# A change to a kernel

A Trainium2 kernel in Tile for eight cores. Each change is traced through the code before it is run; then its result is given, and at the end why.

## The inputs

From the reference program:

~~~python
D_MODEL = 1024
BATCH = 1
SEQ = 512
DEPTH = 2
GRID_W = 64
HEAD_DIM = 64
EPS = 1e-6
NA_HEADS = 6
NA_WIN_H = 8
NA_WIN_W = 16
A_WIDTH = NA_HEADS * HEAD_DIM
MLA_HEADS = 6
MLA_Q_RANK = 256
MLA_KV_RANK = 128
MLA_NOPE = 64
MLA_ROPE = 32
MLA_QK = MLA_NOPE + MLA_ROPE
MLA_V = 64
B_WIDTH = MLA_HEADS * MLA_V
ROPE_THETA = 10000.0
Q_BLOCK = 128
CONV_GROUPS = 4
CONV_CH = CONV_GROUPS * HEAD_DIM
CONV_W = 3
C_WIDTH = CONV_CH
D_MIX = A_WIDTH + B_WIDTH + C_WIDTH
IN_SIZES = (A_WIDTH, A_WIDTH, A_WIDTH, MLA_Q_RANK, MLA_KV_RANK, MLA_ROPE, C_WIDTH, C_WIDTH, C_WIDTH)
IN_COLS = sum(IN_SIZES)
N_EXPERTS = 16
EXPERT_FF = 1024
CAPACITY_FACTOR = 2
kernel_name = 'hybrid_natten_mla_shortconv_ec_moe'
_drawn_inputs = setup_float32
def setup_float32(seed: int = 0) -> dict:
    key = jax.random.key(0)
    ks = jax.random.split(key, 22)
    f32 = jnp.float32
    def nrm(k, shape, scale):
        return jax.random.normal(k, shape, f32) * scale
    def gain(k, shape):
        return 1.0 + 0.05 * jax.random.normal(k, shape, f32)
    res_scale = (2 * DEPTH) ** -0.5
    return {
        'x': nrm(ks[0], (BATCH, SEQ, D_MODEL), 1.0),
        'norm_mix': gain(ks[1], (DEPTH, D_MODEL)),
        'w_in': nrm(ks[2], (DEPTH, D_MODEL, IN_COLS), D_MODEL ** -0.5),
        'q_norm_a': gain(ks[3], (DEPTH, HEAD_DIM)),
        'k_norm_a': gain(ks[4], (DEPTH, HEAD_DIM)),
        'rpb': nrm(ks[5], (DEPTH, NA_HEADS, 2 * NA_WIN_H - 1, 2 * NA_WIN_W - 1), 0.1),
        'cq_norm': gain(ks[6], (DEPTH, MLA_Q_RANK)),
        'w_uq': nrm(ks[7], (DEPTH, MLA_Q_RANK, MLA_HEADS * MLA_QK), MLA_Q_RANK ** -0.5),
        'ckv_norm': gain(ks[8], (DEPTH, MLA_KV_RANK)),
        'w_ukv': nrm(ks[9], (DEPTH, MLA_KV_RANK, MLA_HEADS * (MLA_NOPE + MLA_V)), MLA_KV_RANK ** -0.5),
        'q_norm_b': gain(ks[10], (DEPTH, MLA_QK)),
        'k_norm_b': gain(ks[11], (DEPTH, MLA_QK)),
        'conv_w': nrm(ks[12], (DEPTH, CONV_W, CONV_CH), CONV_W ** -0.5),
        'out_norm': gain(ks[13], (DEPTH, D_MIX)),
        'w_out': nrm(ks[14], (DEPTH, D_MIX, D_MODEL), D_MIX ** -0.5 * res_scale),
        'norm_ffn': gain(ks[15], (DEPTH, D_MODEL)),
        'w_router': nrm(ks[16], (DEPTH, D_MODEL, N_EXPERTS), D_MODEL ** -0.5),
        'b_router': nrm(ks[17], (DEPTH, N_EXPERTS), 0.01),
        'w_gate': nrm(ks[18], (DEPTH, N_EXPERTS, D_MODEL, EXPERT_FF), D_MODEL ** -0.5),
        'w_up': nrm(ks[19], (DEPTH, N_EXPERTS, D_MODEL, EXPERT_FF), D_MODEL ** -0.5),
        'w_down': nrm(ks[20], (DEPTH, N_EXPERTS, EXPERT_FF, D_MODEL), EXPERT_FF ** -0.5),
    }
def setup_float32(seed=0):
    import zlib
    import numpy as np
    out = dict(_drawn_inputs(seed))
    spreads = {}
    factors = {'b_router': 22.387}
    for name, (base, spread) in spreads.items():
        noise = np.random.default_rng([zlib.crc32(name.encode()), seed]).standard_normal(out[name].shape)
        drawn = base * np.exp(spread * noise) if base else spread * noise
        out[name] = jnp.asarray(drawn.astype(out[name].dtype))
    for name, factor in factors.items():
        out[name] = (out[name] * factor).astype(out[name].dtype)
    return out
def setup_inputs():
    return {k: jnp.asarray(v).astype(jnp.bfloat16) for k, v in setup_float32(0).items()}
~~~

## The kernel

This version passes the check below. Parts that the changes do not touch are left out, as marked.

~~~python
import ml_dtypes
import numpy as np
import concourse.bass as bass
from concourse import mybir
F32 = mybir.dt.float32
BF = mybir.dt.bfloat16
ALU = mybir.AluOpType
AF = mybir.ActivationFunctionType
AX = mybir.AxisListType
ALL = ("core_a", "core_b", "hbm")
GROUPS = [list(range(8))]
NEG = -30000.0
EPS = 1e-6
NRING = 12
def input_shard_spec():
    s = (None, ALL, None, None)
    return {"w_gate": s, "w_up": s, "w_down": s, "conv_w": (None, None, ALL)}
def _consts():
    bfd = ml_dtypes.bfloat16
    p = np.arange(128)
    hi, lo = p // 64, p % 64
    ident = np.eye(128, dtype=np.float32)
# ... lines 23 to 32 left out
    J = (lo[:, None] == lo[None, :]).astype(np.float32)
    R = np.arange(8)
# ... lines 35 to 43 left out
    T = np.arange(4)[None, :] * 128 + p[:, None]
# ... lines 45 to 54 left out
def bc(ap, n):
    return ap.unsqueeze(len(ap.shape)).to_broadcast(list(ap.shape) + [n])
def kernel(tc, ins, outs):
    nc = tc.nc
    V, A, G, SP = nc.vector, nc.scalar, nc.gpsimd, nc.sync
# ... lines 60 to 66 left out
    hd = pid % 6
    def dap(name, off, dims):
        return bass.AP(ins[name], off, dims)
    def sync_dep(a, b):
        tc.add_manual_dep(a.ins, b.ins.name, mybir.DependencyInfo(mybir.DependencyClass.Sync, mybir.DependencyReason.DATA), reason="pace")
    with tc.sbuf_pool(name="sb", bufs=1) as sb, tc.sbuf_pool(name="wk", bufs=2) as wk, tc.sbuf_pool(name="f2p", bufs=4) as f2p, tc.sbuf_pool(name="rg", bufs=NRING) as rg, tc.psum_pool(name="pp", bufs=7) as pp, tc.psum_pool(name="pw", bufs=1) as pw:
        def ps(dt=F32):
            return pp.tile([128, 512 if dt == F32 else 1024], dt, name="ps", tag="ps")
        def f2(name):
            return f2p.tile([128, 512], F32, name=name, tag="f2")
        stream = []
        depth = [2]
        def wdma(out, in_):
            d = SP.dma_start(out=out, in_=in_)
            stream.append(d)
            if len(stream) > depth[0]:
                sync_dep(d, stream[-1 - depth[0]])
            return d
        ring = {}
# ... lines 86 to 90 left out
        nxt = [0]
        def load_conv(l, w, gate=None):
            src = ins["w_in"][l].rearrange("(k p) c -> p k c", p=128)
            depth[0] = 3
            for t in range(3):
                d = wdma(w[:, :, 192 + t * 32:224 + t * 32], src[:, :, bass.ds(pid * 32 + (1568 + t * 256), 32)])
                if gate is not None:
                    sync_dep(d, gate)
            depth[0] = 2
        def load_unit(u):
            w = rg.tile([128, 8, 512], BF, name="ring", tag="ring")
# ... lines 102 to 118 left out
            elif u[0] == "w_down":
                src = ins["w_down"][l, u[2]].rearrange("(k p) f -> p k f", p=128)
                for dh in range(2):
                    o = dh * 512 + u[3] * 256
                    ds.append(wdma(w[:, :, dh * 256:dh * 256 + 256], src[:, :, o:o + 256]))
            else:
                src = ins[u[0]][l, u[2]].rearrange("(k p) f -> p k f", p=128)
                for q in range(2):
                    ds.append(wdma(w[:, 4 * q:4 * q + 4, :], src[:, 4 * q:4 * q + 4, u[3] * 512:u[3] * 512 + 512]))
            ring[u] = w
            return ds
        def prefetch(n, gate=None):
            for _ in range(n):
                if nxt[0] < len(units):
                    ds = load_unit(units[nxt[0]])
                    if gate is not None:
                        for d in ds[:4]:
                            sync_dep(d, gate)
                        gate = None
                    nxt[0] += 1
        A.preload_act_table_set("natural_log_exp_and_others")
        xb = sb.tile([128, 512], BF, name="xb")
        xv = ins["x"][0].rearrange("(r n c) (h f) -> n h c r f", r=8, n=8, c=8, h=2)
        cf = sb.tile([128, cf_np.shape[1]], F32, name="cf")
        grow = sb.tile([128, 2, 2, 512], BF, name="grow")
        cbf = sb.tile([128, cbf_np.shape[1]], BF, name="cbf")
        A.dma_start(out=xb[0:64, :], in_=xv[bass.ds(pid, 1), 0].squeeze(0))
        A.dma_start(out=xb[64:128, :], in_=xv[bass.ds(pid, 1), 1].squeeze(0))
        SP.dma_start(out=cf[:], in_=cf_d[:, :])
        for h in range(2):
            gd = SP.dma_start(out=grow[h * 64:(h + 1) * 64, 0], in_=dap("norm_mix", h * 512, [[0, 64], [1024, 2], [1, 512]]))
        gd = A.dma_start(out=cbf[:], in_=cbf_d[:, :])
        prm = sb.tile([32, 128], BF, name="prm")
        V.memset(prm[:], 0.0)
        prefetch(1)
        w16 = sb.tile([8, 2, 6, 248], BF, name="w16", tag="bigB")
        for l in range(2):
            SP.dma_start(out=w16[:, l], in_=dap("rpb", l * 2790, [[31, 8], [465, 6], [1, 248]]))
        oneh = sb.tile([8, 56], BF, name="oneh")
        SP.dma_start(out=oneh[:], in_=oneh_d[:, :])
        prefetch(1, gd)
        prc = sb.tile([6, 128], BF, name="prc")
        pq = sb.tile([128, 6], F32, name="pq")
        G.dma_start(out=prc[0:4, :], in_=ins["cq_norm"][:, :].rearrange("l (h p) -> (l h) p", p=128))
        G.dma_start(out=prc[4:6, :], in_=ins["ckv_norm"][:, :])
        wuq_b = sb.tile([128, 2, 2, 96], BF, name="wuq_b")
        for l in range(2):
            G.dma_start(out=wuq_b[:, l], in_=ins["w_uq"][l].rearrange("(k p) c -> p k c", p=128)[:, :, bass.ds(hd * 96, 96)])
        wukv = sb.tile([128, 2, 128], BF, name="wukv")
        G.dma_start(out=wukv[:], in_=ins["w_ukv"][:, :, bass.ds(hd * 128, 128)].rearrange("l p c -> p l c"))
        for i, nm in enumerate(("q_norm_a", "k_norm_a", "q_norm_b", "k_norm_b")):
            G.dma_start(out=prm[6 + 2 * i:8 + 2 * i, 0:96 if i > 1 else 64], in_=ins[nm][:, :])
        rot = f2("rot")
        ropg = sb.tile([128, 2, 2, 32], BF, name="ropg")
        mask = sb.tile([128, 4, 32], BF, name="mask", tag="mask")
        prg = sb.tile([12, 128], BF, name="prg")
        def mid_params(gate):
            d = A.dma_start(out=prm[14:20, 0:32], in_=ins["conv_w"][:, :, :].rearrange("l t c -> (l t) c"))
            sync_dep(d, gate)
            A.dma_start(out=prm[20:24, :], in_=dap("out_norm", 768, [[1024, 2], [128, 2], [1, 128]]))
            d = SP.dma_start(out=rot[:, 0:256].rearrange("p (b c) -> p b c", b=4), in_=rot_d[:, :, :])
            sync_dep(d, gate)
            for i, nm in enumerate(("q_norm_b", "k_norm_b")):
                SP.dma_start(out=ropg[:, i], in_=dap(nm, 64, [[0, 128], [96, 2], [1, 32]]))
            SP.dma_start(out=mask[:], in_=mask_d[:, :, :])
        brow = sb.tile([128, 2, 16], BF, name="brow")
        wr = sb.tile([128, 2, 8, 16], BF, name="wr")
        idxrow = f2("idxrow")
        def late_params():
            G.tensor_copy(identf, ident)
            G.tensor_tensor(out=I2, in0=ident[:, 0:64], in1=ident[:, 64:128], op=ALU.add)
            for e in range(2):
                G.tensor_copy(M[e][e * 64:e * 64 + 64, :], J[e * 64:e * 64 + 64, :])
            for l in range(2):
                for z in range(2):
                    G.dma_start(out=prg[6 * l:6 * l + 6, z * 64:z * 64 + 64], in_=dap("out_norm", l * 1024 + z * 384, [[64, 6], [1, 64]]))
            G.dma_start(out=brow[:], in_=dap("b_router", 0, [[0, 128], [16, 2], [1, 16]]))
            for l in range(2):
                G.dma_start(out=wr[:, l], in_=ins["w_router"][l].rearrange("(k p) e -> p k e", p=128))
            for h in range(2):
                G.dma_start(out=grow[h * 64:(h + 1) * 64, 1], in_=dap("norm_ffn", h * 512, [[0, 64], [1024, 2], [1, 512]]))
        J = cf[:, 0:128]
        neps, sqn, e1, e64, e96, e256, e384, ec1 = (cf[:, 128 + i:129 + i] for i in range(8))
        idxcol = cf[:, 136:144]
        kc = cf[:, 144:176]
        ident = cbf[:, 0:128]
        iota = cbf[:, 128:192]
        krsel = cbf[0:32, 192:256]
        cg = sb.tile([128, 704], F32, name="cg")
        identf = cg[:, 0:128]
        BO = cg[:, 128:256]
        M = [cg[:, 256:384], cg[:, 384:512]]
        I2 = cg[:, 512:576]
        onesf = cg[:, 576:704]
        V.memset(cg[:, 128:512], 0.0)
        V.memset(onesf, 1.0)
        for h in range(2):
            V.memset(BO[h * 64:h * 64 + 64, h * 64:h * 64 + 64], 1.0)
        x = sb.tile([128, 512], F32, name="x")
        def allgather(out_ap, in_ap, pat, key="repeat"):
            with tc.collective(replica_groups=GROUPS, shared_outs=[out_ap], sems=1) as cc:
                inc = cc.remote_dma_broadcast_einops(out_ap, in_ap, remote_sem=cc.sems[0], **{key: pat})
                cc.wait_inc(cc.sems[0], inc if isinstance(inc, int) else 16, acquire=[out_ap])
        def rsq(out, in_, bias, scale=1.0):
            A.activation(out, in_, AF.Ln, bias=bias, scale=scale)
            return A.activation(out, out, AF.Exp, scale=-0.5)
        wps = pw.tile([128, 512], F32, name="warm")
# ... lines 226 to 230 left out
            def matmul(*a, **k):
                lastpe[0] = nc.tensor.matmul(*a, **k)
                return lastpe[0]
            @staticmethod
            def transpose(*a, **k):
                lastpe[0] = nc.tensor.transpose(*a, **k)
                return lastpe[0]
        T = PE
        def warm(n, after=None):
            with tc.issue_after(lastpe[0].ins):
                for i in range(n):
                    w = nc.tensor.matmul(wps[:], lhsT=ident, rhs=grow[:, 0].rearrange("p l f -> p (l f)")[:, 0:512], start=True, stop=True)
                    if after is not None and i == 0:
                        sync_dep(w, after)
            lastpe[0] = w
        def norm(gi, l, x):
            junk = wk.tile([128, 512], BF, name="junk", tag="junk")
            ss = wk.tile([128, 2], F32, name="ss", tag="ss")
            p = ps()
            np_ = 2 if (gi == 0 and l) else 1
            for h in range(np_):
                o = slice(h * 512 // np_, (h + 1) * 512 // np_)
# ... lines 253 to 256 left out
            r = wk.tile([128, 1], F32, name="r", tag="r")
            rsq(r[:], p[:, 0:1], e1)
            hn = sb.tile([128, 512], BF, name="hn", tag="hn")
            V.scalar_tensor_tensor(out=hn[:], in0=x[:], scalar=r[:], in1=grow[:, gi, l, :], op0=ALU.mult, op1=ALU.mult)
            pt = ps(BF)
            for c in range(4):
                T.transpose(pt[:, c * 128:(c + 1) * 128], hn[:, c * 128:(c + 1) * 128], ident)
            hT = sb.tile([128, 4, 128], BF, name="hT", tag="hT")
# ... lines 265 to 267 left out
        def softmax(S, n, lsum, j):
            nm = wk.tile([128, 1], F32, name="nm", tag="nm")
            V.tensor_reduce(out=nm[:], in_=S[:, 0:n], axis=AX.X, op=ALU.max, negate=True)
            P = wk.tile([128, 512], BF, name="P", tag="P", bufs=3)
            lastexp[0] = A.activation(P[:, 0:n], S[:, 0:n], AF.Exp, bias=nm[:], accum_out=lsum[:, j:j + 1])
            return P
        X = sb.tile([128, 256], BF, name="Xc")
        V.memset(X[64:128, 0:128], 0.0)
        kTa = sb.tile([64, 640], BF, name="kTa")
        V.memset(kTa[:, 0:64], 0.0)
        V.memset(kTa[:, 576:640], 0.0)
        vx = sb.tile([128, 4, 64], BF, name="vx")
        V.memset(vx[0:64, 3], 0.0)
        V.memset(vx[64:128, 0], 0.0)
        up = sb.tile([32, 528], BF, name="up")
        V.memset(up[:, 0:1], 0.0)
        V.memset(up[:, 527:528], 0.0)
        pc = sb.tile([128, 32], F32, name="pc")
        pg = sb.tile([128, 12], F32, name="pg")
        gka = sb.tile([64, 2], F32, name="gka")
        gkb = sb.tile([96, 2], F32, name="gkb")
        gcv = sb.tile([128, 4], F32, name="gcv")
        dgw = sb.tile([32, 6, 32], BF, name="dgw")
        bob = sb.tile([128, 128], BF, name="bob")
        oneb = sb.tile([128, 128], BF, name="oneb")
        nind = sb.tile([128, 2], BF, name="nind")
# ... lines 294 to 299 left out
        rope = sb.tile([128, 2, 2, 4, 64], F32, name="rope")
        wuq = sb.tile([128, 2, 2, 128], BF, name="wuq")
        w16t = sb.tile([8, 2, 47, 8], BF, name="w16t")
        V.memset(w16t[:], 0.0)
        biasM = sb.tile([128, 2, 4, 256], BF, name="biasM")
        tau = sb.tile([128, 8, 512], BF, name="tau")
        def derive_a():
            pt = ps(BF)
            T.transpose(pt[:, 0:6], prc[:], ident[0:6, 0:6])
            V.tensor_copy(pq[:], pt[:, 0:6])
            for l in range(2):
                for k in range(2):
                    A.activation(wuq[:, l, k, 0:96], wuq_b[:, l, k, :], AF.Copy, scale=pq[:, 2 * l + k:2 * l + k + 1])
                A.activation(wukv[:, l], wukv[:, l], AF.Copy, scale=pq[:, 4 + l:5 + l])
            wq4 = wuq[:].rearrange("p l k c -> p (l k) c")
            V.tensor_copy(wq4[:, :, 96:112], wq4[:, :, 80:96])
            V.tensor_copy(wq4[:, :, 112:128], wq4[:, :, 64:80])
        def derive_b():
            pt = ps(BF)
            T.transpose(pt[:, 0:32], prm[:], ident[0:32, 0:32])
            V.tensor_copy(pc[:], pt[:, 0:32])
            V.tensor_tensor(out=gka[:], in0=pc[0:64, 6:8], in1=pc[0:64, 8:10], op=ALU.mult)
            V.tensor_scalar(out=gka[:], in0=gka[:], scalar1=8.0, scalar2=None, op0=ALU.mult)
            V.memset(gkb[:], 96.0 ** 0.5)
            V.tensor_tensor(out=gkb[0:64, :], in0=pc[0:64, 10:12], in1=pc[0:64, 12:14], op=ALU.mult)
            V.tensor_scalar(out=gkb[0:64, :], in0=gkb[0:64, :], scalar1=96.0 ** 0.5, scalar2=None, op0=ALU.mult)
            V.tensor_scalar(out=gcv[:], in0=pc[:, 20:24], scalar1=16.0, scalar2=None, op0=ALU.mult)
            for t in range(3):
                G.tensor_tensor(out=dgw[:, t], in0=ident[0:32, 0:32], in1=pc[0:32, 14 + t:15 + t].to_broadcast([32, 32]), op=ALU.mult)
        def derive_rope(E, l):
            rv = rot[:, 0:256].rearrange("p (b c) -> p b c", b=4)
            if True:
                for i in range(2):
                    for o0, o1, i0, i1 in ((0, 32, 0, 32), (32, 48, 16, 32), (48, 64, 0, 16)):
                        E.tensor_tensor(out=rope[:, i, l, :, o0:o1], in0=rv[:, :, o0:o1], in1=ropg[:, i, l, i0:i1].unsqueeze(1).to_broadcast([128, 4, i1 - i0]), op=ALU.mult)
        def derive_c():
            pt = ps(BF)
            T.transpose(pt[:, 0:12], prg[:], ident[0:12, 0:12])
            V.tensor_scalar(out=pg[:], in0=pt[:, 0:12], scalar1=384.0 ** 0.5, scalar2=None, op0=ALU.mult)
        def derive_d():
            for t in range(3, 6):
                G.tensor_tensor(out=dgw[:, t], in0=ident[0:32, 0:32], in1=pc[0:32, 14 + t:15 + t].to_broadcast([32, 32]), op=ALU.mult)
        def derive_w(l):
            return V.tensor_copy(w16t[:, l, 8:39], w16[:, l, bass.ds(hd, 1), :].squeeze(1).rearrange("p (k o) -> p o k", k=8))
        def derive_bias(l):
            pb = ps()
            for i in range(4):
                for g in range(4):
                    c = 4 * g + i
                    T.matmul(pb[32 * g:32 * g + 32, 0:256], lhsT=oneh[:, 24 - 8 * i:56 - 8 * i], rhs=w16t[:, l, 15 - c:47 - c, :].rearrange("p o k -> p (o k)"), start=(i == 0), stop=(i == 3), tile_position=(0, 32 * g))
            return pb
        def derive_mask(l, pb, bs=range(4)):
            for b in bs:
                V.tensor_tensor(out=biasM[:, l, b].rearrange("p (k r) -> p k r", r=8), in0=bc(mask[:, b], 8), in1=pb[:, 0:256].rearrange("p (k r) -> p k r", r=8), op=ALU.add)
        def derive_tau(R0, R1):
            if R0 == 0:
                V.scalar_tensor_tensor(out=idxrow[:].rearrange("p (c r) -> p c r", r=8), in0=iota[:, 0:8].unsqueeze(1).to_broadcast([128, 64, 8]), scalar=64.0, in1=bc(iota, 8), op0=ALU.mult, op1=ALU.add)
            for R in range(R0, R1):
                V.tensor_scalar(out=tau[:, R, :], in0=idxrow[:], scalar1=idxcol[:, R:R + 1], scalar2=-1e-36, op0=ALU.is_lt, op1=ALU.mult)
        for l in range(2):
            wl, wn = ring["lat", l], ring["na", l]
            hn, hT = norm(0, l, Xp if l else xb)
            with tc.issue_after(hTop[0].ins):
                V.tensor_copy(x[:], Xp[:] if l else xb[:])
            agT = sb.tile([128, 8, 4, 128], BF, name="agT", tag="bigA")
            allgather(agT[:].rearrange("p r c t -> p r (c t)"), hT[:].rearrange("p c t -> p (c t)"), "R p f -> S p R f")
            def hk(k):
                return hT[:, k % 4, (k // 4) * 64:(k // 4) * 64 + 64]
            def ak(R, k):
                return agT[:, R, k % 4, (k // 4) * 64:(k // 4) * 64 + 64]
            if l == 0:
                mid_params(hTop[0])
            P3 = ps()
            for k in range(8):
                T.matmul(P3[0:64, 0:256], lhsT=hk(k), rhs=wl[:, k, 0:256], start=(k == 0), stop=(k == 7))
                T.matmul(P3[64:128, 128:288], lhsT=hk(k), rhs=wl[:, k, 256:416], start=(k == 0), stop=(k == 7))
            if l:
                warm(5)
            else:
                dw = derive_w(0)
                pb0 = derive_bias(0)
                with tc.issue_after(dw.ins):
                    derive_tau(0, 3)
            st = wk.tile([128, 1], F32, name="st", tag="st")
            junk = wk.tile([128, 512], BF, name="junk", tag="junk")
            A.activation(junk[0:64, 0:256], P3[0:64, 0:256], AF.Square, accum_out=st[0:64, :])
            A.activation(junk[64:128, 0:128], P3[64:128, 128:256], AF.Square, accum_out=st[64:128, :])
            V.tensor_copy(X[64:128, 0:32], P3[64:128, 256:288])
            rc_ = wk.tile([128, 1], F32, name="rc_", tag="rc_")
            rco = rsq(rc_[:], st[:], neps)
            V.tensor_scalar(out=X[0:64, :], in0=P3[0:64, 0:256], scalar1=rc_[0:64, :], scalar2=sqn[0:64, :], op0=ALU.mult, op1=ALU.mult)
            V.tensor_scalar(out=X[64:128, 128:256], in0=P3[64:128, 128:256], scalar1=rc_[64:128, :], scalar2=sqn[64:128, :], op0=ALU.mult, op1=ALU.mult)
            pt = ps(BF)
            for c in range(2):
                T.transpose(pt[:, c * 128:(c + 1) * 128], X[:, c * 128:(c + 1) * 128], ident)
            cT = sb.tile([128, 256], BF, name="cT", tag="cT")
            cTo = V.tensor_copy(cT[:], pt[:, 0:256])
            if l == 0:
                load_conv(0, wn, cTo)
            if l:
                warm(4)
            else:
                derive_rope(V, 0)
                dw1 = derive_w(1)
                with tc.issue_after(rco.ins):
                    derive_a()
                with tc.issue_after(dw1.ins):
                    derive_tau(3, 8)
            agL = sb.tile([128, 8, 2, 128], BF, name="agL", tag="agL")
            allgather(agL[:].rearrange("p r c t -> p r (c t)"), cT[:], "R p f -> S p R f")
            PA, PV = ps(), ps()
            if l:
                SA = [ps(), ps()]
                for i in range(2):
                    T.matmul(SA[i][:, :], lhsT=ident, rhs=biasM[:, l, 2 * i:2 * i + 2, :].rearrange("p b k -> p (b k)"), start=True, stop=False, skip_group_check=True)
            for b in range(4):
                for k in range(8):
                    for g in range(2):
                        m = T.matmul(PA[g * 64:g * 64 + 64, b * 128:b * 128 + 128], lhsT=ak(2 * b + g, k), rhs=wn[:, k, 0:128], start=(k == 0), stop=(k == 7))
                        if b == 2 and k == g == 0:
                            gate = m
            for b in range(4):
                for k in range(8):
                    for g in range(2):
                        T.matmul(PV[g * 64:g * 64 + 64, b * 128:b * 128 + 64], lhsT=ak(2 * b + g, k), rhs=wn[:, k, 128:192], start=(k == 0), stop=(k == 7))
            depth[0] = 3
            prefetch(2 if l else 4, gate)
            depth[0] = 2
            prefetch(3 if l else 1)
            sqa = f2("sqa")
            A.activation(sqa[:], PA[:], AF.Square)
            ssa = wk.tile([128, 8], F32, name="ssa", tag="ssa")
            ssao = V.tensor_reduce(out=ssa[:], in_=sqa[:].rearrange("p (j c) -> p j c", j=8), axis=AX.X, op=ALU.add)
            ra_ = wk.tile([128, 8], F32, name="ra_", tag="ra_")
            rsq(ra_[:], ssa[:], e64)
            ah = sb.tile([128, 8, 64], BF, name="ah", tag="ah")
            aho = V.tensor_tensor(out=ah[:], in0=PA[:].rearrange("p (j c) -> p j c", j=8), in1=bc(ra_[:], 64), op=ALU.mult)
            PQ, PK = ps(), ps()
            for b in range(4):
# ... lines 439 to 441 left out
                for PX, o, lt, w in ((PK, 0, (1, slice(0, 128)), wukv[:, l, 0:64]), (PV, 64, (1, slice(0, 128)), wukv[:, l, 64:128]), (PK, 64, (0, slice(0, 32)), krsel)):
                    for g in range(2):
                        T.matmul(PX[g * 64:g * 64 + 64, b * 128 + o:b * 128 + o + 64], lhsT=agL[lt[1], 2 * b + g, lt[0], 64:128], rhs=w, start=True, stop=True)
            if l == 0:
                derive_b()
                with tc.issue_after(ssao.ins):
                    derive_mask(0, pb0, (0, 1))
                with tc.issue_after(aho.ins):
                    derive_mask(0, pb0, (2, 3))
                SA = [ps(), ps()]
                for i in range(2):
                    T.matmul(SA[i][:, :], lhsT=ident, rhs=biasM[:, l, 2 * i:2 * i + 2, :].rearrange("p b k -> p (b k)"), start=True, stop=False, skip_group_check=True)
            pta = ps(BF)
            for b in range(4):
                for i in range(2):
                    T.transpose(pta[0:64, i * 512 + b * 128:i * 512 + b * 128 + 128], ah[:, 2 * b + i, :], ident)
            qTa = sb.tile([64, 512], BF, name="qTa", tag="qTa")
            A.activation(kTa[:, 64:576], pta[0:64, 512:1024], AF.Copy, scale=gka[:, l:l + 1])
            V.tensor_copy(qTa[:], pta[0:64, 0:512])
            for b in range(4):
                T.matmul(SA[b // 2][:, b % 2 * 256:b % 2 * 256 + 256], lhsT=qTa[:, b * 128:b * 128 + 128], rhs=kTa[:, b * 128:b * 128 + 256], start=False, stop=True, skip_group_check=True)
            PC = ps()
            for k in range(8):
                T.matmul(PC[0:96, :].rearrange("p (r t) -> p r t", r=8), lhsT=wn[:, k, 192:288], rhs=agT[:, :, k % 4, (k // 4) * 64:(k // 4) * 64 + 64], start=(k == 0), stop=(k == 7))
            PVv = PV[:].rearrange("p (b i c) -> p b i c", b=4, i=2)
            vN = sb.tile([128, 4, 2, 64], BF, name="vN", tag="vN")
            qk = sb.tile([128, 2, 4, 96], BF, name="qk", tag="qk")
            rp = f2("rp")
            rpv = rp[:].rearrange("p (i b c) -> p i b c", i=2, b=4)
            ssb = wk.tile([128, 8], F32, name="ssb", tag="ssb")
            for i, PX in enumerate((PQ, PK)):
# ... lines 473 to 477 left out
                V.tensor_reduce(out=ssb[:, 4 * i:4 * i + 4], in_=sqv, axis=AX.X, op=ALU.add)
            with tc.issue_after(sqo_.ins):
                A.copy(vN[:], PVv)
            G.tensor_copy(vx[0:64, 0:3, :], vN[0:64, 1:4, 0, :])
            G.tensor_copy(vx[64:128, 1:4, :], vN[64:128, 0:3, 0, :])
            rb = wk.tile([128, 8], F32, name="rb", tag="rb")
            rbo = rsq(rb[:], ssb[:], e96)
            ccs = f2("ccs")
            with tc.issue_after(rbo.ins):
                A.copy(ccs[0:32, :], PC[64:96, :])
                A.copy(ccs[32:64, :], PC[32:64, :])
# ... lines 489 to 495 left out
            if l == 0:
                with tc.issue_after(rro.ins):
                    derive_rope(G, 1)
            ptb = [ps(BF), ps(BF)]
# ... lines 500 to 502 left out
            qTb = sb.tile([96, 512], BF, name="qTb", tag="qTb")
            kTb = sb.tile([96, 512], BF, name="kTb", tag="kTb")
            kto = A.activation(kTb[:], ptb[1][0:96, 0:512], AF.Copy, scale=gkb[:, l:l + 1])
            nma = wk.tile([128, 4], F32, name="nma", tag="nma")
            def nmax(i, after):
                with tc.issue_after(after.ins):
                    return V.tensor_reduce(out=nma[:, 2 * i:2 * i + 2], in_=SA[i][:].rearrange("p (b k) -> p b k", b=2), axis=AX.X, op=ALU.max, negate=True)
            nmo = nmax(0, qko)
            with tc.issue_after(nmo.ins):
                upm = V.tensor_tensor(out=up[:, 8:520], in0=PC[0:32, :], in1=ccs[0:32, :], op=ALU.mult)
            G.tensor_copy(up[:, 1:8], up[:, 512:519])
            upo = G.tensor_copy(up[:, 520:527], up[:, 9:16])
            if l == 0:
                with tc.issue_after(upo.ins):
                    late_params()
            with tc.issue_after(upm.ins):
                qtbo = V.tensor_copy(qTb[:], ptb[0][0:96, 0:512])
            nmax(1, qtbo)
            lsum = wk.tile([128, 8], F32, name="lsum", tag="lsum")
            O = ps()
            SM = [None] * 4
            def smla(b):
                SM[b] = ps()
                T.matmul(SM[b][:, :], lhsT=qTb[:, b * 128:b * 128 + 128], rhs=kTb[:], start=True, stop=True)
            smla(0)
            smla(1)
            pt = ps(BF)
            Pas = []
            for b in range(4):
                P = wk.tile([128, 256], BF, name="Pa", tag="Pa", bufs=4)
# ... lines 533 to 540 left out
            for h in range(2):
                PT = wk.tile([128, 2, 2, 128], BF, name="PTa", tag="PTa")
# ... lines 543 to 547 left out
            for b in range(4):
                PT = PTs[b // 2]
                T.matmul(O[:, b * 128:b * 128 + 64], lhsT=PT[:, b % 2, 0, :], rhs=vN[:, b, 0, :], start=True, stop=False)
                T.matmul(O[:, b * 128:b * 128 + 64], lhsT=PT[:, b % 2, 1, :], rhs=vx[:, b, :], start=False, stop=True)
            def tp(b):
                ptm = ps(BF)
                for c in range(4):
                    T.transpose(ptm[:, c * 128:(c + 1) * 128], Ps[b][:, c * 128:(c + 1) * 128], ident)
                PT = wk.tile([128, 4, 128], BF, name="PT", tag="PT")
                if b % 2:
                    A.copy(PT[:].rearrange("p c t -> p (c t)"), ptm[:, 0:512])
                else:
                    V.tensor_copy(PT[:].rearrange("p c t -> p (c t)"), ptm[:, 0:512])
                return PT
            def om(b, PT):
                for c in range(4):
                    T.matmul(O[:, b * 128 + 64:b * 128 + 128], lhsT=PT[:, c, :], rhs=vN[:, c, 1, :], start=(c == 0), stop=(c == 3))
# ... lines 565 to 567 left out
            PY = ps()
# ... lines 569 to 571 left out
            Ps.append(softmax(SM[3], 512, lsum, 7))
            om(1, Pm[1])
            yb = sb.tile([32, 512], BF, name="yb", tag="yb")
            ybo = V.tensor_tensor(out=yb[:], in0=PY[32:64, :], in1=ccs[32:64, :], op=ALU.mult)
            for b in (2, 3):
                om(b, tp(b))
            if l == 0:
                with tc.issue_after(ybo.ins):
                    derive_c()
            linv = wk.tile([128, 8], F32, name="linv", tag="linv")
            V.reciprocal(out=linv[:], in_=lsum[:])
            o = sb.tile([128, 4, 128], BF, name="o", tag="o")
            V.tensor_tensor(out=o[:].rearrange("p b (i c) -> p (b i) c", i=2), in0=O[:].rearrange("p (j c) -> p j c", j=8), in1=bc(linv[:], 64), op=ALU.mult)
            pt = ps(BF)
            for b in range(4):
                T.transpose(pt[:, b * 128:b * 128 + 128], o[:, b, :], ident)
            oT = sb.tile([128, 8, 64], BF, name="oT", tag="oT")
            gate = V.tensor_copy(oT[:].rearrange("p s t -> p (s t)"), pt[:, 0:512])
            depth[0] = 2 if l else 3
            prefetch(2, gate)
            depth[0] = 2
            prefetch(1)
            wo = [ring["out", l, dh] for dh in range(2)]
            Y = ps()
            T.matmul(Y[:, :], lhsT=identf, rhs=x[:], start=True, stop=False, skip_group_check=True)
            def outp(lt, kk, stop):
                for dh in range(2):
                    T.matmul(Y[dh * 64:dh * 64 + 64, :], lhsT=lt, rhs=wo[dh][:, kk, :], start=False, stop=stop, skip_group_check=True)
            rcO = sb.tile([128, 8, 64], BF, name="rcO", tag="rcO")
            rcY = sb.tile([32, 8, 64], BF, name="rcY", tag="rcY")
            with tc.collective(replica_groups=GROUPS, shared_outs=[rcY[:], rcO[:]], sems=2) as cc:
                i0 = cc.remote_dma_broadcast_einops(rcY[:], yb[:].rearrange("p (s f) -> p s f", s=8), remote_sem=cc.sems[0], rearrange="R p S f -> S p R f")
                i1 = cc.remote_dma_broadcast_einops(rcO[:], oT[:], remote_sem=cc.sems[1], rearrange="R p S f -> S p R f")
                cc.wait_inc(cc.sems[0], i0, acquire=[rcY[:]])
                cc.wait_inc(cc.sems[1], i1, acquire=[rcO[:]])
            yv = sb.tile([128, 2, 64], BF, name="yv", tag="yv")
            for j in range(4):
                V.tensor_copy(yv[32 * j:32 * j + 32, :, :], rcY[:].rearrange("p (h j) f -> p j h f", j=4)[:, j])
            sqo = wk.tile([128, 512], BF, name="junk", tag="junk")
# ... lines 611 to 615 left out
            ro = wk.tile([128, 64], F32, name="ro", tag="ro")
            rsq(ro[:], po[:, 0:64], e384)
            ysq = wk.tile([128, 2, 64], BF, name="ysq", tag="ysq")
# ... lines 619 to 622 left out
            rcv = wk.tile([128, 64], F32, name="rcv", tag="rcv")
            rsq(rcv[:], pcv[:, 0:64], e256)
            yT = sb.tile([128, 2, 64], BF, name="yT", tag="yT")
# ... lines 626 to 628 left out
            mO = sb.tile([128, 6, 64], BF, name="mO", tag="mO")
# ... lines 630 to 633 left out
            for R in range(6):
                outp(mO[:, R, :], R, False)
            for h in range(2):
                outp(yT[:, h, :], 6 + h, h == 1)
            warm(2)
            if l == 0:
                with tc.issue_after(mop.ins):
                    derive_d()
            xg = sb.tile([128, 512], BF, name="xg", tag="xg")
            xgo = V.tensor_tensor(out=xg[:], in0=Y[:], in1=grow[:, 1, l, :], op=ALU.mult)
            pt = ps(BF)
            for c in range(4):
                T.transpose(pt[:, c * 128:(c + 1) * 128], xg[:, c * 128:(c + 1) * 128], ident)
            junk = wk.tile([128, 512], BF, name="junk", tag="junk")
            ss = wk.tile([128, 2], F32, name="ss", tag="ss")
            sqx = A.activation(junk[:], Y[:], AF.Square, scale=1.0 / 32.0, accum_out=ss[:, 0:1])
            sync_dep(sqx, xgo)
            p = ps()
            T.matmul(p[:, 0:1], lhsT=J, rhs=ss[:, 0:1], start=True, stop=True)
            hT = sb.tile([128, 4, 128], BF, name="hT", tag="hT")
            V.tensor_copy(hT[:].rearrange("p c t -> p (c t)"), pt[:, 0:512])
            rn = wk.tile([128, 1], F32, name="r", tag="r")
            rsq(rn[:], p[:, 0:1], e1)
            xo = A.copy(x[:], Y[:])
            L = ps()
            for d in range(2):
                for k in range(8):
                    T.matmul(L[d * 64:d * 64 + 64, 0:16], lhsT=hk(k), rhs=wr[:, l, k, :], start=(k == 0), stop=(k == 7))
            warm(10)
            lg = wk.tile([128, 16], F32, name="lg", tag="lg")
            V.scalar_tensor_tensor(out=lg[:], in0=L[:, 0:16], scalar=rn[:], in1=brow[:, l, :], op0=ALU.mult, op1=ALU.add)
            nm = wk.tile([128, 1], F32, name="nm", tag="nm")
            V.tensor_reduce(out=nm[:], in_=lg[:], axis=AX.X, op=ALU.max, negate=True)
            ex = wk.tile([128, 8, 2], F32, name="ex", tag="ex")
            es = wk.tile([128, 1], F32, name="es", tag="es")
            A.activation(ex[:].rearrange("p s e -> p (s e)"), lg[:], AF.Exp, bias=nm[:], accum_out=es[:])
            rs = wk.tile([128, 1], F32, name="rs", tag="rs")
            V.reciprocal(out=rs[:], in_=es[:])
            affp = sb.tile([128, 8], F32, name="affp", tag="affp")
            for e in range(2):
                gate = V.tensor_scalar(out=affp[e * 64:e * 64 + 64, :], in0=ex[e * 64:e * 64 + 64, :, e], scalar1=rs[e * 64:e * 64 + 64, :], scalar2=None, op0=ALU.mult)
            hn = sb.tile([128, 512], BF, name="hn", tag="hn")
            with tc.issue_after(gate.ins):
                V.scalar_tensor_tensor(out=hn[:], in0=x[:], scalar=rn[:], in1=grow[:, 1, l, :], op0=ALU.mult, op1=ALU.mult)
            acol = sb.tile([128, 8], F32, name="acol", tag="acol")
            agH = sb.tile([128, 8, 512], BF, name="agH", tag="bigB")
            with tc.collective(replica_groups=GROUPS, shared_outs=[acol[:], agH[:]], sems=2) as cc:
                i0 = cc.remote_dma_broadcast_einops(acol[:], affp[:], remote_sem=cc.sems[0], rearrange="R p S -> S p R")
                i1 = cc.remote_dma_broadcast_einops(agH[:], hn[:], remote_sem=cc.sems[1], repeat="R p f -> S p R f")
                cc.wait_inc(cc.sems[0], i0, acquire=[acol[:]])
                cc.wait_inc(cc.sems[1], i1, acquire=[agH[:]])
            depth[0] = 3
            prefetch(6 if l else 7, gate)
            depth[0] = 2
            dgf = f2("dg")
            dg = dgf[:].rearrange("p (r t) -> p r t", r=8)
            A2 = ps()
            for h in range(2):
                V.tensor_tensor(out=dg[:, 4 * h:4 * h + 4], in0=I2.unsqueeze(1).to_broadcast([128, 4, 64]), in1=bc(acol[:, 4 * h:4 * h + 4], 64), op=ALU.mult)
                T.matmul(A2[:, h * 256:h * 256 + 256], lhsT=BO, rhs=dgf[:, h * 256:h * 256 + 256], start=True, stop=True)
            rk = sb.tile([128, 2, 8], F32, name="rk", tag="rk")
            G.tensor_copy(rk[:, :, 4:8], acol[:].rearrange("p (h r) -> p h r", h=2))
            D = ps()
            T.matmul(D[:, 0:32], lhsT=onesf, rhs=kc, start=True, stop=False, skip_group_check=True)
            Ds = sb.tile([128, 2, 2, 8], F32, name="Ds", tag="Ds")
            Sm = sb.tile([128, 8, 2, 64], BF, name="Sm", tag="Sm")
            def onehot(r0, r1):
                h = r0 // 4
                V.tensor_tensor(out=Sm[:, r0:r1], in0=iota.unsqueeze(1).unsqueeze(1).to_broadcast([128, r1 - r0, 2, 64]), in1=bc(Ds[:, h, :, r0 % 4:(r1 - 1) % 4 + 1].rearrange("p e r -> p r e"), 64), op=ALU.is_equal)
            def colsums(R, S0, S1):
                for S in range(S0, S1):
                    for d in range(2):
                        T.matmul(D[d * 64:d * 64 + 64, 0:32].rearrange("p (h e r) -> p h e r", h=2, e=2)[:, S // 4, :, S % 4], lhsT=cmp[:, (S - R) * 64:(S - R) * 64 + 64], rhs=nind[:], start=False, stop=False, skip_group_check=True)
            for R in range(8):
                n = 512 - 64 * R
                cmp = wk.tile([128, 512], BF, name="P", tag="P", bufs=3) if R < 4 else wk.tile([128, 256], BF, name="Pa", tag="Pa", bufs=4)
                rkop = V.scalar_tensor_tensor(out=cmp[:, 0:n], in0=A2[:, 64 * R:512], scalar=acol[:, R:R + 1], in1=tau[:, R, 64 * R:512], op0=ALU.subtract, op1=ALU.is_gt, accum_out=rk[:, R // 4, R % 4:R % 4 + 1])
                if R < 4:
                    colsums(R, R + 1, 4)
                if R % 4 == 3:
                    h = R // 4
                    for e in range(2):
                        T.matmul(D[:, h * 16 + e * 8:h * 16 + e * 8 + 8], lhsT=M[e], rhs=rk[:, h, :], start=False, stop=True, skip_group_check=True)
                    if h == 0:
                        A.copy(Ds[:, h].rearrange("p e r -> p (e r)"), D[:, h * 16:h * 16 + 16])
                        sd = sb.tile([128, 2, 2, 64], BF, name="sd", tag="sd")
                        for i in range(2):
                            for e in range(2):
                                A.activation(sd[:, i, e, :], iota, AF.Abs, scale=-1.0, bias=Ds[:, 0, e, i:i + 1])
                        A.activation(Sm[:, 0:2], sd[:], AF.Relu, scale=-1.0, bias=ec1)
                colsums(R, max(R + 1, 4), 8)
                if R == 7:
# ... lines 726 to 731 left out
            abf = sb.tile([128, 8, 2], BF, name="abf", tag="abf")
            G.tensor_copy(abf[:].rearrange("p (h r) e -> p h e r", h=2), Ds[:, :, :, 4:8])
            xsT = sb.tile([128, 8, 128], BF, name="xsT", tag="xsT")
            Gp = [ps(), ps()]
            for c in range(4):
                for R in range(8):
                    for dh in range(2):
                        if True:
                            T.matmul(Gp[dh][:, c * 128:c * 128 + 128], lhsT=agH[dh * 64:dh * 64 + 64, R, c * 128:c * 128 + 128], rhs=Sm[dh * 64:dh * 64 + 64, R].rearrange("p e s -> p (e s)"), start=(R == 0), stop=(R == 7), skip_group_check=True)
            pt = ps(BF)
            for R in range(8):
# ... lines 743 to 749 left out
            STm = sb.tile([128, 8, 64], BF, name="STm", tag="STm")
            A.copy(STm[:].rearrange("p r t -> p (r t)"), pt[:, 0:512])
            gc = sb.tile([128, 1], F32, name="gc", tag="gc")
# ... lines 753 to 755 left out
            def ffn(nm_, q, i0, i1):
                if i0 == 0:
                    Hgu[nm_, q] = ps()
                H = Hgu[nm_, q]
                for i in range(i0, i1):
                    k = (0, 1, 4, 5, 2, 3, 6, 7)[i]
                    for e in range(2):
                        T.matmul(H[e * 64:e * 64 + 64, :], lhsT=xsT[:, k, e * 64:e * 64 + 64], rhs=ring[nm_, l, e, q][:, k, :], start=(i == 0), stop=(i == 7))
# ... lines 764 to 767 left out
            hg = [wk.tile([128, 512], BF, name="hg", tag="PT") for q in range(2)]
            def silu(q):
                sg, vv = f2("sg"), f2("vv")
                A.activation(sg[:], Hgu["w_gate", q][:], AF.Exp, scale=-1.0)
                A.activation(sg[:], sg[:], AF.Ln, bias=ec1)
                A.activation(sg[:], sg[:], AF.Exp, scale=-1.0)
                V.tensor_tensor(out=vv[:], in0=sg[:], in1=Hgu["w_gate", q][:], op=ALU.mult)
                vvs.append(vv)
# ... lines 776 to 779 left out
            hTe = [sb.tile([128, 4, 128], BF, name="hTe", tag=t) for t in ("o", "oT")]
            Yp = [ps(), ps()]
            pth = ps(BF)
            def hidT(q):
                for c in range(4):
                    T.transpose(pth[:, q * 512 + c * 128:q * 512 + c * 128 + 128], hg[q][:, c * 128:c * 128 + 128], ident)
                V.tensor_copy(hTe[q][:].rearrange("p c t -> p (c t)"), pth[:, q * 512:q * 512 + 512])
            def down(a, f0, f1):
                for f in range(f0, f1):
                    for e in range(2):
                        m = T.matmul(Yp[a][e * 64:e * 64 + 64, :], lhsT=hTe[f // 4][:, f % 4, e * 64:e * 64 + 64], rhs=ring["w_down", l, e, a][:, f, :], start=(f == 0), stop=(f == 7))
                return m
# ... lines 792 to 799 left out
            ysg = sb.tile([128, 2, 512], BF, name="ysg", tag="ysg")
            cs = sb.tile([128, 2, 8, 256], BF, name="cs", tag="bigA")
            rc = sb.tile([128, 2, 8, 256], BF, name="rc", tag="bigB")
            def combine(a):
                for S2 in range(4):
                    C = ps()
                    for S in (2 * S2, 2 * S2 + 1):
                        for dh in range(2):
                            T.matmul(C[dh * 64:dh * 64 + 64, S % 2 * 256:S % 2 * 256 + 256], lhsT=STm[:, S, :], rhs=ysg[:, a, dh * 256:dh * 256 + 256], start=True, stop=True)
                    dst = cs[:, a, 2 * S2:2 * S2 + 2, :].rearrange("p s f -> p (s f)")
                    last = ((V.tensor_copy, V.tensor_copy, A.copy, A.copy) if a == 0 else (V.tensor_copy, A.copy, A.copy, V.tensor_copy))[S2](dst, C[:, :])
                return last
            def gated(a):
                A.activation(ysg[:, a], Yp[a][:, :], AF.Copy, scale=gc[:])
            gated(0)
            with tc.issue_after(dl.ins):
                down(1, 4 if l else 0, 8)
            gated(1)
            combine(0)
            last = combine(1)
            if l == 0:
                prefetch(1, last)
                with tc.issue_after(last.ins):
                    derive_mask(1, derive_bias(1))
            with tc.collective(replica_groups=GROUPS, shared_outs=[rc[:]], sems=2) as cc:
                inc = [cc.remote_dma_broadcast_einops(rc[:, a], cs[:, a], remote_sem=cc.sems[a], rearrange="R p S f -> S p R f") for a in range(2)]
                for a in range(2):
# ... lines 827 to 838 left out
        fin = sb.tile([64, 8, 2, 512], BF, name="fin", tag="bigA")
# ... lines 840 to 850 left out
~~~

## The check

Each version is built for the chip and then run in the instruction-level simulator with its race detector on. The run must end, and the outputs must be finite and agree with the reference within bounds. A version can fail by a data race, a semaphore race, a deadlock, NaN or inf, wrong values, a read of memory that it has not written, or a refusal by the build. The simulator fills memory that was never written with NaN and refuses most reads of bytes that still belong to an earlier tile. Tile gives a tile its slot at its first write; tiles of one tag take their slots in the order in which the code first writes them, while other ready work may be reordered; a deadlock over slots is found when the kernel is built. The race detector takes semaphore waits and drains, with what follows from them, as order. Queue order serves between TensorE's matmuls and transposes, except in the row-tile case below; on another engine it does not order a compute instruction's write after an earlier compute instruction's read, whatever the distance. It also counts as data races, when nothing orders them, two engines on one PSUM bank and 32-partition quadrant, reads included; two matmuls from different row tiles of one tiling mode into one bank and quadrant; and two Pool instructions in which different Q7 cores both read or both write the same 16 partitions, the cores being counted from each operand's start partition. A wait on an engine's compute instruction covers its earlier compute instructions. Most reads of SBUF or PSUM bytes last written under another tensor's name are refused, padding included.

## Change 1, to the kernel above

~~~diff
--- before.py
+++ after.py
@@ -188,15 +188,17 @@
             G.tensor_copy(identf, ident)
             G.tensor_tensor(out=I2, in0=ident[:, 0:64], in1=ident[:, 64:128], op=ALU.add)
             for e in range(2):
-                G.tensor_copy(M[e][e * 64:e * 64 + 64, :], J[e * 64:e * 64 + 64, :])
+                G.tensor_copy(mb[e * 64:e * 64 + 64, e, :], J[e * 64:e * 64 + 64, :])
             for l in range(2):
                 for z in range(2):
                     G.dma_start(out=prg[6 * l:6 * l + 6, z * 64:z * 64 + 64], in_=dap("out_norm", l * 1024 + z * 384, [[64, 6], [1, 64]]))
             G.dma_start(out=brow[:], in_=dap("b_router", 0, [[0, 128], [16, 2], [1, 16]]))
-            for l in range(2):
-                G.dma_start(out=wr[:, l], in_=ins["w_router"][l].rearrange("(k p) e -> p k e", p=128))
+            late_router(G, 0)
+        def late_router(E, l):
+            if True:
+                E.dma_start(out=wr[:, l], in_=ins["w_router"][l].rearrange("(k p) e -> p k e", p=128))
             for h in range(2):
-                G.dma_start(out=grow[h * 64:(h + 1) * 64, 1], in_=dap("norm_ffn", h * 512, [[0, 64], [1024, 2], [1, 512]]))
+                E.dma_start(out=grow[h * 64:(h + 1) * 64, 1, l], in_=dap("norm_ffn", l * 1024 + h * 512, [[0, 64], [1, 512]]))
         J = cf[:, 0:128]
         neps, sqn, e1, e64, e96, e256, e384, ec1 = (cf[:, 128 + i:129 + i] for i in range(8))
         idxcol = cf[:, 136:144]
@@ -204,13 +206,14 @@
         ident = cbf[:, 0:128]
         iota = cbf[:, 128:192]
         krsel = cbf[0:32, 192:256]
-        cg = sb.tile([128, 704], F32, name="cg")
+        cg = sb.tile([128, 448], F32, name="cg")
         identf = cg[:, 0:128]
         BO = cg[:, 128:256]
-        M = [cg[:, 256:384], cg[:, 384:512]]
-        I2 = cg[:, 512:576]
-        onesf = cg[:, 576:704]
-        V.memset(cg[:, 128:512], 0.0)
+        mb = sb.tile([128, 2, 128], BF, name="mb")
+        V.memset(mb[:], 0.0)
+        I2 = cg[:, 256:320]
+        onesf = cg[:, 320:448]
+        V.memset(BO, 0.0)
         V.memset(onesf, 1.0)
         for h in range(2):
             V.memset(BO[h * 64:h * 64 + 64, h * 64:h * 64 + 64], 1.0)
@@ -369,6 +372,8 @@
                 return agT[:, R, k % 4, (k // 4) * 64:(k // 4) * 64 + 64]
             if l == 0:
                 mid_params(hTop[0])
+            else:
+                late_router(SP, 1)
             P3 = ps()
             for k in range(8):
                 T.matmul(P3[0:64, 0:256], lhsT=hk(k), rhs=wl[:, k, 0:256], start=(k == 0), stop=(k == 7))
@@ -376,10 +381,8 @@
             if l:
                 warm(5)
             else:
-                dw = derive_w(0)
+                derive_w(0)
                 pb0 = derive_bias(0)
-                with tc.issue_after(dw.ins):
-                    derive_tau(0, 3)
             st = wk.tile([128, 1], F32, name="st", tag="st")
             junk = wk.tile([128, 512], BF, name="junk", tag="junk")
             A.activation(junk[0:64, 0:256], P3[0:64, 0:256], AF.Square, accum_out=st[0:64, :])
@@ -396,15 +399,21 @@
             cTo = V.tensor_copy(cT[:], pt[:, 0:256])
             if l == 0:
                 load_conv(0, wn, cTo)
+            depth[0] = 3 if l else 5
+            prefetch(1, cTo)
+            depth[0] = 2 if l else 3
+            prefetch(3)
+            depth[0] = 2
+            prefetch(2)
             if l:
                 warm(4)
             else:
                 derive_rope(V, 0)
-                dw1 = derive_w(1)
+                derive_w(1)
                 with tc.issue_after(rco.ins):
                     derive_a()
-                with tc.issue_after(dw1.ins):
-                    derive_tau(3, 8)
+                with tc.issue_after(cTo.ins):
+                    derive_tau(0, 8)
             agL = sb.tile([128, 8, 2, 128], BF, name="agL", tag="agL")
             allgather(agL[:].rearrange("p r c t -> p r (c t)"), cT[:], "R p f -> S p R f")
             PA, PV = ps(), ps()
@@ -416,16 +425,10 @@
                 for k in range(8):
                     for g in range(2):
                         m = T.matmul(PA[g * 64:g * 64 + 64, b * 128:b * 128 + 128], lhsT=ak(2 * b + g, k), rhs=wn[:, k, 0:128], start=(k == 0), stop=(k == 7))
-                        if b == 2 and k == g == 0:
-                            gate = m
             for b in range(4):
                 for k in range(8):
                     for g in range(2):
                         T.matmul(PV[g * 64:g * 64 + 64, b * 128:b * 128 + 64], lhsT=ak(2 * b + g, k), rhs=wn[:, k, 128:192], start=(k == 0), stop=(k == 7))
-            depth[0] = 3
-            prefetch(2 if l else 4, gate)
-            depth[0] = 2
-            prefetch(3 if l else 1)
             sqa = f2("sqa")
             A.activation(sqa[:], PA[:], AF.Square)
             ssa = wk.tile([128, 8], F32, name="ssa", tag="ssa")
@@ -587,10 +590,7 @@
                 T.transpose(pt[:, b * 128:b * 128 + 128], o[:, b, :], ident)
             oT = sb.tile([128, 8, 64], BF, name="oT", tag="oT")
             gate = V.tensor_copy(oT[:].rearrange("p s t -> p (s t)"), pt[:, 0:512])
-            depth[0] = 2 if l else 3
             prefetch(2, gate)
-            depth[0] = 2
-            prefetch(1)
             wo = [ring["out", l, dh] for dh in range(2)]
             Y = ps()
             T.matmul(Y[:, :], lhsT=identf, rhs=x[:], start=True, stop=False, skip_group_check=True)
@@ -691,7 +691,7 @@
             for h in range(2):
                 V.tensor_tensor(out=dg[:, 4 * h:4 * h + 4], in0=I2.unsqueeze(1).to_broadcast([128, 4, 64]), in1=bc(acol[:, 4 * h:4 * h + 4], 64), op=ALU.mult)
                 T.matmul(A2[:, h * 256:h * 256 + 256], lhsT=BO, rhs=dgf[:, h * 256:h * 256 + 256], start=True, stop=True)
-            rk = sb.tile([128, 2, 8], F32, name="rk", tag="rk")
+            rk = sb.tile([128, 2, 8], BF, name="rk", tag="rk")
             G.tensor_copy(rk[:, :, 4:8], acol[:].rearrange("p (h r) -> p h r", h=2))
             D = ps()
             T.matmul(D[:, 0:32], lhsT=onesf, rhs=kc, start=True, stop=False, skip_group_check=True)
@@ -713,7 +713,7 @@
                 if R % 4 == 3:
                     h = R // 4
                     for e in range(2):
-                        T.matmul(D[:, h * 16 + e * 8:h * 16 + e * 8 + 8], lhsT=M[e], rhs=rk[:, h, :], start=False, stop=True, skip_group_check=True)
+                        T.matmul(D[:, h * 16 + e * 8:h * 16 + e * 8 + 8], lhsT=mb[:, e, :], rhs=rk[:, h, :], start=False, stop=True, skip_group_check=True)
                     if h == 0:
                         A.copy(Ds[:, h].rearrange("p e r -> p (e r)"), D[:, h * 16:h * 16 + 16])
                         sd = sb.tile([128, 2, 2, 64], BF, name="sd", tag="sd")
~~~

### Trace

1. The hunks in order.
   - late_params: the M copies become `mb[e * 64:e * 64 + 64, e, :]`. The router and norm_ffn loads move into `late_router(E, l)`, touching `wr[:, l]` and `grow[..., 1, l]`.
   - Constants: `cg` goes from 704 to 448 F32 columns, `mb` is a new BF tile, and I2 and onesf move.
   - Layer start: `late_router(SP, 1)` is added in layer 1.
   - Layer 0: `derive_tau(0, 3)` and `dw` are removed. `derive_tau(0, 8)` follows cTo (V queue, tags f2 and tau).
   - Prefetch: 1+3+2 after cTo replaces the 2+3 or 4+1 after PV. The prefetch after oT drops to 2 (SP, tag ring).
   - `rk` becomes BF, and the D matmul takes `mb[:, e, :]`.

2. `cg` bounds. identf is 0:128, BO 128:256, I2 256:320 and onesf 320:448, so the last column is 447 of 448. identf and I2 are wholly written by G in late_params. BO gets `V.memset(BO, 0.0)` and then two 64x64 blocks of ones. onesf has its own memset. Nothing is read unwritten. Per partition, `cg` loses 1024 bytes, `mb` adds 512, and `rk` shrinks from 64 to 32, so space does not grow.

3. `mb`. `V.memset(mb[:], 0.0)` writes all 2x128 columns. The copies then write rows 0:64 of e=0 and rows 64:128 of e=1. J is F32 holding 0 and 1, exact in BF. Both copies are SBUF to SBUF, so Pool may run them. The memset is on V and the overwrite on G under the same tile name, so Tile waits between them. Could the two Pool copies clash over Q7 cores? They write rows 0:64 and 64:128, and read the same disjoint halves of J, so they share no 16 partitions. Against the neighbouring identf and I2 instructions, the operands lie in other tiles. Closed.

4. `late_router`. It is defined before the layer loop, and late_params calls it only inside the loop, so the name exists. For l=1, h=1 the offset is 1024+512 = 1536 and the dims are [0,64],[1,512], ending at 2047 of 2048. The destination `grow[64:128, 1, 1]` is [64, 512], which matches. The old form gave the same element for l=1. `wr[:, l]` is [128,8,16] BF from a bf16 input: no cast, so the SP queue is allowed.

5. Are layer 1's rows there before use? `late_router(SP, 1)` stands before P3 in layer 1. The readers, `wr[:, l, k, :]` for L and `grow[:, 1, l, :]` for xg and hn, come later, and Tile makes them wait for the DMAs. Layer 0 reads only l=0, written by `late_router(G, 0)` in late_params, ahead of xg. `warm` reads `grow[:, 0]`, other bytes. Closed.

6. Prefetch count. The visible uses name per layer lat, na, two out, four gate, four up and four down: 16 units, 32 in all. The list itself is left out.
   - Before: 2, then 5+3+7+1 in layer 0 and 5+3+6 in layer 1, total 32.
   - After: 2, then 6+2+7+1 and 6+2+6, total 32.
   - At `wo` the running count is 10 in layer 0 and 26 in layer 1, both before and after.
   
   Every dictionary lookup from `wo` onwards therefore finds the same units.

7. Ring slots, 12 of them. In layer 0 the six new loads bring the total to 8, so no reuse. At layer 1's cTo, 18 units are loaded and the 16 of layer 0 have had their last readers in code, leaving 2 live; six more make 8, and two more make 10. The final 6 make 16 less lat, na and two out, which is 12. Layer 0's 17th unit waits for a gate or up slot, whose matmuls need none of the later loads. Could an earlier SP load block its own gate? The gate cTo depends on P3, X and lat, already loaded. No cycle.

8. `depth`. With depth 5, `stream[-6]` is read only when `len(stream) > 5`, so the index exists, and each edge points back to an older DMA. load_conv sets depth back to 2 before the new line sets 5 or 3, and the last setting is 2. Removing `gate = m` leaves `gate` assigned at oT before `prefetch(2, gate)`; no printed line between reads it.

9. `derive_tau(0, 8)`. R0 is 0, so idxrow is written before R=0..7 read it. All eight tau blocks are written before the `tau[:, R, ...]` reads in the router. f2 first writes run rot, idxrow, sqa, as before; idxrow's last reader still precedes sqa in code. The issue_after edge names cTo, an earlier V instruction that does not need tau. Nothing printed uses `dw` or `dw1` any more.

10. Does BF `rk` spoil ranks? `accum_out` counts up to 512 for R=0, while BF holds integers exactly only to 256. Slots per expert are 2*512/16 = 64, and `iota` is compared over 64 columns. On the reading that kc adds 64*S and nind subtracts the beaten rows (_consts is left out), the other terms are non-negative, so a count at or above 256 stays far above 63. Even accumulation carried in BF would stop at 256, and counts below that are exact. Selected ranks do not change.

11. Columns 4:8 of `rk` hold affinities, now rounded to BF. Their printed reader is `G.tensor_copy(abf..., Ds[:, :, :, 4:8])`, and `abf` is BF: with 0/1 weights and fp32 accumulation into PSUM, rounding earlier gives the same value. The ordering comparison uses A2 and F32 `acol`, both untouched.

12. Operand legality. lhsT `mb[:, e, :]` and rhs `rk[:, h, :]` are both BF [128, ...]; output D is fp32 with `start=False` after the F32 matmul that opened the bank. Different input types in separate matmuls still add as fp32 in PSUM. `rk` slices start at 2-byte multiples, legal by the Trainium skill's SBUF page on operand alignment. V writes columns 0:4 and G columns 4:8, disjoint bytes, and the matmul waits for both.

13. Could the build refuse a BF `accum_out`? All other printed accumulator outputs are F32, so this form is new. The Trainium skill's page on DVE scalar operands says only that accumulator reads reject int32. Whether the builder counts this as low-precision accumulation, or a left-out line permits it, is not printed. This stays open as the only doubt.

14. Weighing. Loads, slots, names and bounds close by count, and the ranking survives the rounding because only ranks below 64 are used. The riskiest new access is the BF `accum_out` into `rk`; its values are safe by `iota` spanning 64 and by `abf` being BF already. A refusal by the build is the remaining risk. The forecast is a pass.

Verdict before the run: it passes the check (chance of passing: 75 in 100).

### Result

The version passed the check.

## Why change 1 passed

A near version deadlocked:

~~~text
concourse.bass_interp.DeadlockException: Deadlock detected!
Tile rr_588 (needed by I-589, InstTensorTensor from kernel.py::495) is waiting for a slot of tag 'f2' of pool 'f2p' (bufs=4); all of that tag's slots are held by ccs_585, idxrow_163, rot_157, rp_569.
If the tiles on a line above must be live at the same time, raise bufs= for their tag or give some of them another tag.
Core 0, ins I-592, InstTensorTensor from kernel.py::498 deadlocked waiting for instruction I-589, InstTensorTensor from kernel.py::495 to complete in instruction I-592
[cut]
~~~

From that version to this one:

~~~diff
--- before.py
+++ after.py
@@ -414,5 +414,5 @@
                     derive_a()
                 with tc.issue_after(cTo.ins):
-                    derive_tau(0, 6)
+                    derive_tau(0, 8)
             agL = sb.tile([128, 8, 2, 128], BF, name="agL", tag="agL")
             allgather(agL[:].rearrange("p r c t -> p r (c t)"), cT[:], "R p f -> S p R f")
@@ -582,5 +582,4 @@
                 with tc.issue_after(ybo.ins):
                     derive_c()
-                    derive_tau(6, 8)
             linv = wk.tile([128, 8], F32, name="linv", tag="linv")
             V.reciprocal(out=linv[:], in_=lsum[:])
~~~

The tight place is tag `f2`, with `bufs=4`. In layer 0 `rot` stays live until `derive_rope(G, 1)`, which sits under `tc.issue_after(rro.ins)`. `rp` and `ccs` are also held when `rr` needs a slot, and the message lists both as holders. `rr` therefore needs the fourth slot, which `idxrow` still holds in the near version.

In the passing version `derive_tau(0, 8)` is the last reader of `idxrow`, and it stands before `sqa` is first written. `idxrow` is released early, so `rr` gets a slot.

The near version stopped at `derive_tau(0, 6)` and put `derive_tau(6, 8)` under `tc.issue_after(ybo.ins)`. That kept `idxrow` live past `ybo`, which reads `ccs`. The message shows the result: all four slots are held by `ccs_585`, `idxrow_163`, `rot_157` and `rp_569`, while `rr_588` waits. The freeing of `rot` likely waits on `rr` itself, through `rro`, whose defining lines are left out; the lines that tie `ybo` back to `rr` are left out too.

The deciding rule comes from the message and the code: a tag's slot returns only after its tile's last reader, so no reader may be made to wait for work that needs a slot of that tag when no other slot of the tag can be released first. Tile found the cycle when the near version was built. The BF `accum_out` and `mb` are part of the version that passed. No chip run is shown.

The trace in hindsight. Step 9 came nearest to the deciding fact with "idxrow's last reader still precedes sqa in code", which is true. It stopped at `sqa`, though: it never counted the four `f2` slots up to `rr`, where the near version broke. The recounts hold: 32 units both ways, 10 and 26 at `wo`, 12 live in the ring, 1024 bytes off `cg` against 512 for `mb`. Step 3 set `identf` and `I2` aside because their operands lie in other tiles, while the Pool rule as printed counts partitions; the firmer ground is that the kernel above already makes these copies from the same start partitions and passes. The pass settles step 13's doubt: the build took the BF `accum_out`. Step 10 rested on a reading of `_consts`, and step 11 silently on `kc` adding nothing in columns 4:8; both are left out, and the result agrees with both.

To carry over. When a change moves the last reader of a tile in a shared tag, list every later tile of that tag up to the point where all `bufs` slots are held, and check that at least one of those slots is released without waiting on the tile still asking for a slot.
